# A change to a kernel

A Trainium2 kernel in Tile for eight cores. Each change is traced through the code before it is run; then its result is given, and at the end why.

## The inputs

From the reference program:

~~~python
D_MODEL = 1024
BATCH = 1
SEQ = 512
DEPTH = 1
N_META = 16
BLOCK = 128
PAD = BLOCK - N_META
CHUNK = 64
HG_HEADS = D_MODEL // 128
HG_DK = 128
HG_DV = 128
HG_KDIM = HG_HEADS * HG_DK
HG_WIDTH = HG_HEADS * HG_DV
DA_HEADS = D_MODEL // 128
DA_D = 64
DA_WIDTH = DA_HEADS * 2 * DA_D
ROPE_DIM = DA_D // 4
ROPE_THETA = 500000.0
EPS = 1e-6
PROJ_SIZES = (HG_KDIM, HG_KDIM, HG_WIDTH, HG_WIDTH,
              DA_WIDTH, DA_WIDTH, DA_WIDTH, DA_WIDTH, D_MODEL, D_MODEL)
PROJ_WIDTH = sum(PROJ_SIZES)
kernel_name = "hgrn2_diffattn_gated_hybrid"
_drawn_inputs = setup_float32
def setup_float32(seed: int = 0) -> dict:
    key = jax.random.key(0)
    ks = jax.random.split(key, 14)
    f32 = jnp.float32
    nrm = lambda k, shape, s: jax.random.normal(k, shape, f32) * s
    return {
        "x": nrm(ks[0], (BATCH, SEQ, D_MODEL), 1.0),
        "meta_tokens": nrm(ks[1], (N_META, D_MODEL), 1.0),
        "norm_g": 1.0 + nrm(ks[2], (DEPTH, D_MODEL), 0.02),
        "w_in": nrm(ks[3], (DEPTH, D_MODEL, PROJ_WIDTH), D_MODEL ** -0.5),
        "hg_lb_logits": nrm(ks[4], (DEPTH + 1, HG_KDIM), 0.5),
        "hg_norm_g": 1.0 + nrm(ks[5], (DEPTH, HG_DV), 0.02),
        "da_lambda": nrm(ks[6], (DEPTH, 4, DA_D), 0.1),
        "da_norm_g": 1.0 + nrm(ks[7], (DEPTH, 2 * DA_D), 0.02),
        "w_branch_a": nrm(ks[8], (DEPTH, HG_WIDTH, D_MODEL), HG_WIDTH ** -0.5),
        "w_branch_b": nrm(ks[9], (DEPTH, DA_WIDTH, D_MODEL), DA_WIDTH ** -0.5),
        "w_out": nrm(ks[10], (DEPTH, D_MODEL, D_MODEL), D_MODEL ** -0.5),
        "final_g": 1.0 + nrm(ks[11], (D_MODEL,), 0.02),
    }
def setup_float32(seed=0):
    import zlib
    import numpy as np
    out = dict(_drawn_inputs(seed))
    spreads = {}
    factors = {'norm_g': 3.44, 'hg_norm_g': 8.0, 'da_norm_g': 8.0, 'final_g': 2.827}
    for name, (base, spread) in spreads.items():
        noise = np.random.default_rng([zlib.crc32(name.encode()), seed]).standard_normal(out[name].shape)
        drawn = base * np.exp(spread * noise) if base else spread * noise
        out[name] = __import__('jax').numpy.asarray(drawn.astype(out[name].dtype))
    for name, factor in factors.items():
        out[name] = (out[name] * factor).astype(out[name].dtype)
    return out
def setup_inputs():
    return {k: jnp.asarray(v).astype(jnp.bfloat16) for k, v in setup_float32(0).items()}
~~~

## The kernel

This version passes the check below. Lines that stand in the diff are not repeated here, as marked.

~~~python
import math
import numpy as np
import ml_dtypes
import concourse.bass as bass
from concourse import mybir
F32 = mybir.dt.float32
BF = mybir.dt.bfloat16
ALU = mybir.AluOpType
ACT = mybir.ActivationFunctionType
AX = mybir.AxisListType
D = 1024
EPS = 1e-6
LAM_INIT = 0.8 - 0.6 * math.exp(-0.3 * 0)
GROUPS = [list(range(8))]
LV = 6
def input_shard_spec():
    return {}
def _constants():
    r = np.arange(128)
    neg = np.where(r[None, :] <= r[:, None], 0.0, -1e30).astype(np.float32)
    swap = np.zeros((128, 128), np.float32)
    half = 8
    inv = 500000.0 ** (-np.arange(half, dtype=np.float32) * 2.0 / 16)
    pos = np.arange(528, dtype=np.float32)
    ang = pos[:, None] * inv[None, :].astype(np.float32)
    cos, sin = np.cos(ang), np.sin(ang)
    c = np.ones((128, 528), np.float32)
    s = np.zeros((128, 528), np.float32)
    for b in (0, 64):
        for j in range(half):
            a, e = b + j, b + half + j
            c[a] = cos[:, j]
            c[e] = cos[:, j]
            s[a] = sin[:, j]
            s[e] = -sin[:, j]
            swap[e, a] = 1.0
            swap[a, e] = 1.0
    lm = np.zeros((128, LV, 32), np.float32)
    sp = (r % 32)[:, None]
    tt = np.arange(32)[None, :]
    lm[:, 0] = sp == tt
    for i, h in enumerate((1, 2, 4, 8, 16)):
        lm[:, i + 1] = (sp // (2 * h) == tt // (2 * h)) & ((sp // h) % 2 == 0) & ((tt // h) % 2 == 1)
    c1 = np.concatenate([neg, swap, lm.reshape(128, -1)], 1)
    c2 = np.concatenate([c, s], 1)
    return c1.astype(ml_dtypes.bfloat16), c2.astype(ml_dtypes.bfloat16)
def kernel(tc, ins, outs):
    nc = tc.nc
    x, meta, w_in = ins["x"], ins["meta_tokens"], ins["w_in"]
    out = outs[0]
    c1n, c2n = _constants()
    c1d = nc.inline_tensor(c1n, name="cst_a")
    c2d = nc.inline_tensor(c2n, name="cst_b")
    with (
        tc.sbuf_pool(name="sb", bufs=1) as sb,
        tc.sbuf_pool(name="rot", bufs=2) as rot,
        tc.psum_pool(name="pj", bufs=2) as pjp,
        tc.psum_pool(name="sp", bufs=2) as spp,
        tc.psum_pool(name="op", bufs=2) as opp,
        tc.psum_pool(name="wk", bufs=2) as wkp,
    ):
        def pj():
            return pjp.tile([128, 512], F32, name="pj", tag="pj")
        def wk(shape=(128, 512), dt=F32):
            return wkp.tile(list(shape), dt, name="wk", tag="wk")
        def sp(shape=(128, 512), dt=F32):
            return spp.tile(list(shape), dt, name="sp", tag="sp")
        def op(shape=(128, 512), dt=F32):
            return opp.tile(list(shape), dt, name="op", tag="op")
        xs = [sb.tile([128, D], BF, name=f"x{j}") for j in range(4)]
        mt = sb.tile([128, D], BF, name="mt")
# ... lines 72 to 79 stand in the diff
                                pattern=[[-1, 128]], channel_multiplier=1)
        ident = ident[:]
        mhalf = sb.tile([128, 8], F32, name="mhalf")
        nc.gpsimd.memset(mhalf[:], -0.5)
# ... lines 84 to 97 stand in the diff
        nc.gpsimd.dma_start(out=sm2[3:4, :], in_=ins["da_norm_g"][:, :])
        lamr = sb.tile([128, 256], BF, name="lamr")
        nc.gpsimd.dma_start(
            out=lamr[:], in_=ins["da_lambda"][0].rearrange("a b -> (a b)").unsqueeze(0).to_broadcast([128, 256]))
        load_w("hq")
        load_w("ak")
        c1 = sb.tile([128, 256 + LV * 32], BF, name="c1")
        c2 = sb.tile([128, 1056], BF, name="c2")
        nc.sync.dma_start(out=c2[:], in_=c2d[:, :])
        nc.sync.dma_start(out=c1[:], in_=c1d[:, :])
# ... lines 108 to 114 stand in the diff
        cosT, sinT = c2[:, 0:528], c2[:, 528:1056]
        wA = sb.tile([128, 8, D], BF, name="wA")
        wB = sb.tile([128, 8, D], BF, name="wB")
        wO = sb.tile([128, 8, D], BF, name="wO")
        for t, n in ((wA, "w_branch_a"), (wB, "w_branch_b"), (wO, "w_out")):
            v = ins[n][0].rearrange("(k p) c -> p k c", p=128)
            for q in range(4):
                nc.sync.dma_start(out=t[:, 2 * q:2 * q + 2, :], in_=v[:, 2 * q:2 * q + 2, :])
        xr = sb.tile([64, D], BF, name="xr")
        nc.sync.dma_start(out=xr[:], in_=x[0, bass.ds(pid * 64, 64), :])
        fgr = sb.tile([128, 512], BF, name="fgr")
        for hf_ in range(2):
            nc.sync.dma_start(out=fgr[64 * hf_:64 * hf_ + 64, :],
                              in_=ins["final_g"][512 * hf_:512 * hf_ + 512].unsqueeze(0).to_broadcast([64, 512]))
        warm = sb.tile([128, 1], F32, name="warm")
        nc.scalar.activation(warm[:], mhalf[:, 0:1], ACT.Exp)
        wz = sb.tile([128, 512], BF, name="wz")
# ... lines 132 to 140 stand in the diff
        ss = sb.tile([128, 10], F32, name="ss")
        rs = sb.tile([128, 5], F32, name="rs")
        dgr = sb.tile([128, 5, 128], F32, name="dgr")
# ... lines 144 to 182 stand in the diff
            for k in range(8):
                nc.tensor.matmul(ps[:], wt[n][:, k, :], uT[:, k, :], start=k == 0, stop=k == 7)
                if with_meta:
# ... lines 186 to 197 stand in the diff
        nc.vector.tensor_copy(cols[:, 8:12], pst2[:])
        lbt = sb.tile([128, 4], F32, name="lbt")
        nc.vector.tensor_sub(lbt[:, 0:1], cols[:, 8:9], cols[:, 9:10])
        nc.scalar.activation(lbt[:, 0:1], lbt[:, 0:1], ACT.Tanh, scale=0.5)
        fa, fb, fnb = lbt[:, 1:2], lbt[:, 2:3], lbt[:, 3:4]
        nc.vector.tensor_scalar(fa, lbt[:, 0:1], 0.25, 0.75, ALU.mult, ALU.add)
        nc.vector.tensor_scalar(fb, lbt[:, 0:1], -0.25, 0.25, ALU.mult, ALU.add)
        nc.vector.tensor_scalar(fnb, lbt[:, 0:1], 0.25, -0.25, ALU.mult, ALU.add)
        ps, pm = proj("hf", True)
        th = sb.tile([128, 528], F32, name="th")
        nc.vector.tensor_mul(th[:, 0:16], pm[:], rb[:, 0:16])
        nc.vector.tensor_mul(th[:, 16:528], ps[:], rbs)
        nc.scalar.activation(th[:], th[:], ACT.Tanh, scale=0.5)
        F = {1: sb.tile([128, 528], F32, name="F1")}
        K = {1: sb.tile([128, 528], BF, name="K1")}
        nc.vector.tensor_scalar(F[1][:], th[:], fb, fa, ALU.mult, ALU.add)
        nc.scalar.activation(K[1][:], th[:], ACT.Identity, scale=fnb, bias=fb)
        ps, _ = proj("hq")
        qd = sb.tile([128, 512], BF, name="qd")
        nc.vector.tensor_mul(qd[:], ps[:], rbs)
        Q = {1: sb.tile([128, 512], BF, name="Q1")}
        nc.vector.tensor_mul(Q[1][:], qd[:], F[1][:, 16:528])
        cosr = sb.tile([128, 528], F32, name="cosr")
        sinr = sb.tile([128, 528], F32, name="sinr")
        nc.gpsimd.tensor_mul(cosr[:], rb[:], cosT)
        nc.gpsimd.tensor_mul(sinr[:], rb[:], sinT)
        qk = {}
        kTm = sb.tile([128, 32], BF, name="kTm")
        nc.gpsimd.memset(kTm[:], 0.0)
        for n, scl in (("ak", 1.0), ("aq", 0.125)):
            ps, pm = proj(n, n == "ak")
            w = 528 if n == "ak" else 512
            m0 = w - 512
            a = sb.tile([128, w], BF, name=f"ra_{n}")
            b = sb.tile([128, w], BF, name=f"rb_{n}")
            nc.vector.tensor_mul(b[:, m0:], ps[:], sinr[:, 16:528])
            nc.vector.tensor_mul(a[:, m0:], ps[:], cosr[:, 16:528])
            r = sb.tile([128, w], BF, name=f"rot_{n}")
            psw = wk()
            nc.tensor.matmul(psw[:], swap, b[:, m0:], start=True, stop=False)
            nc.tensor.matmul(psw[:], ident, a[:, m0:], start=False, stop=True)
            nc.scalar.mul(r[:, m0:], psw[:], scl)
            if pm is not None:
                nc.vector.tensor_mul(b[:, 0:16], pm[:], sinr[:, 0:16])
                nc.vector.tensor_mul(a[:, 0:16], pm[:], cosr[:, 0:16])
                psw2 = op([128, 16])
                nc.tensor.matmul(psw2[:], swap, b[:, 0:16], start=True, stop=False)
                nc.tensor.matmul(psw2[:], ident, a[:, 0:16], start=False, stop=True)
                nc.scalar.copy(r[:, 0:16], psw2[:])
            if pm is not None:
                for hh in range(2):
                    pr = slice(64 * hh, 64 * hh + 64)
                    nc.scalar.copy(kTm[pr, 16 * hh:16 * hh + 16], psw2[pr, :])
            qk[n] = r
        qT, kT = qk["aq"], qk["ak"]
        V = sb.tile([128, 5, 256], BF, name="V")
        for rb_ in (0, 2):
            pv = pj()
            for b in range(2):
                for k in range(8):
                    nc.tensor.matmul(pv[:, 256 * b:256 * b + 256], uT[:, k, 128 * (rb_ + b):128 * (rb_ + b) + 128],
                                     wvv[:, k, :], start=k == 0, stop=k == 7)
            for b in range(2):
                nc.scalar.mul(V[:, rb_ + b + 1, :], pv[:, 256 * b:256 * b + 256], rs[:, rb_ + b:rb_ + b + 1])
        pv = wk()
        for k in range(8):
            a = k % 4
            nc.tensor.matmul(pv[32 * a:32 * a + 32, 0:256], uTm[:, k, :], wvv[:, k, :], start=k < 4, stop=k >= 4,
                             tile_position=(0, 32 * a))
        nc.scalar.mul(V[:, 0, :], pv[:, 0:256], rs[:, 4:5])
        AT = sb.tile([128, 4, 512], BF, name="AT")
        for c in range(4):
            nc.gpsimd.memset(AT[:, c, 128 * c:128 * c + 128], 0.0)
        Km = sb.tile([128, 4, 32], BF, name="Km")
        nc.gpsimd.memset(Km[:, :, 0:16], 0.0)
        P = [[sb.tile([128, 128 + 128 * (i + 1)], BF, name=f"P{i}{h}") for h in range(2)] for i in range(4)]
        for i in range(4):
            for h in range(2):
                nc.gpsimd.memset(P[i][h][:, 0:128].rearrange("p (a t) -> p a t", a=4)[:, :, 0:16], 0.0)
        h = 1
        while h < 256:
            nb = F[h].shape[1]
            if h >= 16:
                nb = 512 // h
            off = F[h].shape[1] - nb
            Fh = F[h][:, off:].rearrange("p (b two) -> p b two", two=2)
            F[2 * h] = sb.tile([128, nb // 2], F32, name=f"F{2 * h}")
            (nc.vector if h == 1 else nc.gpsimd).tensor_mul(F[2 * h][:], Fh[:, :, 0], Fh[:, :, 1])
            ko = 0 if h < 16 else (16 if K[h].shape[1] == 528 else 0)
            kv = K[h][:, ko:].rearrange("p (b two h) -> p b two h", two=2, h=h)
            nkb = kv.shape[1]
            K[2 * h] = sb.tile([128, nkb * 2 * h], BF, name=f"K{2 * h}")
            kn = K[2 * h][:].rearrange("p (b two h) -> p b two h", two=2, h=h)
            nc.gpsimd.tensor_mul(kn[:, :, 0, :], kv[:, :, 0, :], Fh[:, :, 1].unsqueeze(2).to_broadcast([128, nkb, h]))
            nc.scalar.copy(kn[:, :, 1, :], kv[:, :, 1, :])
            so = (nb - 512 // h) // 2
            qv = Q[h][:].rearrange("p (b two h) -> p b two h", two=2, h=h)
            Q[2 * h] = sb.tile([128, 512], BF, name=f"Q{2 * h}")
# ... lines 296 to 302 stand in the diff
        Q512 = sb.tile([128, 256], BF, name="Q512")
        nc.vector.tensor_scalar(Q512[:], Q[256][:, 256:512], F[256][:, 0:1], None, ALU.mult)
        gcol = sb.tile([128, 2], F32, name="gcol")
        nc.vector.tensor_scalar(gcol[:, 0:1], cols[:, 10:11], 0.5, None, ALU.mult)
        nc.vector.tensor_scalar(gcol[:, 1:2], cols[:, 11:12], 0.5 * (1.0 - LAM_INIT), None, ALU.mult)
        lamp = sb.tile([128, 2, 64], F32, name="lamp")
        lams = sb.tile([128, 4], F32, name="lams")
        nlam = lams[:, 3:4]
        lr = lamr[:].rearrange("p (a b c) -> p a b c", a=2, b=2)
        nc.vector.tensor_mul(lamp[:], lr[:, :, 0, :], lr[:, :, 1, :])
        nc.vector.tensor_reduce(lams[:, 0:2], lamp[:], axis=AX.X, op=ALU.add)
        nc.scalar.activation(lams[:, 0:2], lams[:, 0:2], ACT.Exp)
        nc.vector.tensor_sub(lams[:, 2:3], lams[:, 1:2], lams[:, 0:1])
        nc.vector.tensor_scalar(lams[:, 3:4], lams[:, 2:3], -LAM_INIT, None, ALU.add)
        sg = sb.tile([128, 8, 2, 64], BF, name="sg")
        sgr = sb.tile([128, 8, 2, 64], BF, name="sgr")
        snd = [sb.tile([128, 8, 64], BF, name=f"snd{n}") for n in "AB"]
        rcv = [sb.tile([128, 8, 64], BF, name=f"rcv{n}") for n in "AB"]
        fo = sb.tile([128, 512], BF, name="fo")
        fin = sb.tile([128, 8, 512], BF, name="fin")
        nm = sb.tile([128, 8, 2], F32, name="nm")
        ls = sb.tile([128, 8, 2], F32, name="ls")
        nc.gpsimd.memset(ls[:], 0.0)
        dg = sb.tile([128, 8, 128], BF, name="dg")
# ... lines 327 to 416 stand in the diff
        pa, pb = sp(), sp()
        lev = [(qd[:], ks(1)), (Q[1][:], ks(1)), (Q[2][:], ks(2)), (Q[4][:], ks(4)), (Q[8][:], ks(8)),
               (Q[16][:], ks(16))]
        for l, (qq, kk) in enumerate(lev):
            for c in range(4):
                for a in range(4):
                    j = 4 * c + a
                    dst = pa if l < 4 else pb
                    o = (l % 4) * 128 + c * 32
                    nc.tensor.matmul(dst[32 * a:32 * a + 32, o:o + 32], kk[:, 32 * j:32 * j + 32],
                                     qq[:, 32 * j:32 * j + 32], start=True, stop=True,
                                     tile_position=(0, 32 * a))
        for c in range(4):
            for a in (0, 2):
                j = 4 * c + a
                nc.tensor.matmul(pb[32 * a:32 * a + 32, 256 + c * 32:288 + c * 32], ks(32)[:, 32 * j:32 * j + 32],
                                 Q[32][:, 32 * j + 32:32 * j + 64], start=True, stop=True,
                                 tile_position=(0, 32 * a))
        ma = sb.tile([128, 4, 4, 32], BF, name="ma")
        mb = sb.tile([128, 2, 4, 32], BF, name="mb")
        for dst, src, l0, nl in ((ma, pa, 0, 4), (mb, pb, 4, 2)):
            nc.vector.tensor_mul(dst[:], src[:, 0:128 * nl].rearrange("p (l c t) -> p l c t", l=nl, c=4),
                                 lmask[:, l0:l0 + nl, :].unsqueeze(2).to_broadcast([128, nl, 4, 32]))
        nc.vector.tensor_add(ma[:, 0:2], ma[:, 0:2], ma[:, 2:4])
        nc.vector.tensor_add(ma[:, 0:2], ma[:, 0:2], mb[:])
        ATd = AT[:].rearrange("p s (t e) -> p (s t) e", e=32)
        for a in range(4):
            pr = slice(32 * a, 32 * a + 32)
            dview = ATd[pr, a::20, :]
            nc.vector.tensor_add(dview, ma[pr, 0], ma[pr, 1])
            if a in (0, 2):
                nc.scalar.copy(ATd[pr, a + 1::20, :], pb[pr, 256:384].rearrange("p (c t) -> p c t", c=4))
        p1, p2, p3 = wk(), wk(), sp()
        nc.tensor.matmul(p1[:, 0:128], ks(128)[:, 0:128], Q[128][:, 128:256], start=True, stop=True)
        nc.tensor.matmul(p1[:, 128:384], K[256][:, 0:128], Q[256][:, 256:512], start=True, stop=True)
        nc.tensor.matmul(p1[:, 384:512], ks(128)[:, 256:384], Q[128][:, 384:512], start=True, stop=True)
        nc.tensor.matmul(p2[:, 0:256], K[256][:, 128:256], Q[256][:, 256:512], start=True, stop=True)
        for c in range(4):
            nc.tensor.matmul(p2[0:64, 256 + 64 * c:320 + 64 * c], ks(64)[:, 128 * c:128 * c + 64],
                             Q[64][:, 128 * c + 64:128 * c + 128], start=True, stop=True)
        nc.tensor.matmul(p3[:, 0:256], Kmb, Q[256][:, 0:256], start=True, stop=True)
        nc.tensor.matmul(p3[:, 256:512], Kmb, Q512[:], start=True, stop=True)
        nc.scalar.copy(AT[:, 0, 128:512], p1[:, 0:384])
        nc.scalar.copy(AT[:, 2, 384:512], p1[:, 384:512])
        nc.scalar.copy(AT[:, 1, 256:512], p2[:, 0:256])
        for c in range(4):
            nc.vector.tensor_copy(AT[0:64, c, 128 * c + 64:128 * c + 128], p2[0:64, 256 + 64 * c:320 + 64 * c])
        ATm = sb.tile([128, 512], BF, name="ATm")
        nc.scalar.copy(ATm[:], p3[:])
        oA = op()
        for i in range(4):
            o = oA[:, 128 * i:128 * i + 128]
# ... lines 469 to 481 stand in the diff
            nc.vector.tensor_mul(zr[:], ps[:], rbs)
            t = rot.tile([128, 512], BF, name="tg", tag="tz")
            nc.scalar.activation(t[:], zr[:], ACT.Tanh, scale=0.5)
            nc.vector.tensor_scalar(sg[:, :, ab, :], t[:].rearrange("p (s f) -> p s f", s=8), 0.5, 0.5, ALU.mult,
                                    ALU.add)
        pair = sb.tile([128, 128], F32, name="pair")
        for a in range(2):
            for b in range(2):
                nc.gpsimd.tensor_copy(pair[64 * a:64 * a + 64, 64 * b:64 * b + 64],
                                      ident[64 * a:64 * a + 64, 64 * a:64 * a + 64])
        m_ = sb.tile([128, 8, 64], BF, name="m")
        mA = sb.tile([128, 8, 64], BF, name="mA")
        mB = sb.tile([128, 8, 64], BF, name="mB")
        def branch(ab, half, dst):
            w = (wA, wB)[ab]
            y = wk([128, 4, 64])
            for d in range(4):
                for k in range(8):
                    c = 128 * (4 * half + d)
                    nc.tensor.matmul(y[:, d, :], w[:, k, c:c + 128], rcv[ab][:, k, :], start=k == 0, stop=k == 7)
            hs = slice(4 * half, 4 * half + 4)
            nc.vector.tensor_mul(dst[:, hs, :], y[:], sgr[:, hs, ab, :])
        with tc.collective(replica_groups=GROUPS, shared_outs=[rcv[0][:], rcv[1][:], sgr[:], fin[:]], sems=4) as cc:
            def swap_rows(dst, src, i):
                inc = cc.remote_dma_broadcast_einops(dst, src, remote_sem=cc.sems[i], rearrange="R p S f -> S p R f")
                cc.wait_inc(cc.sems[i], inc, acquire=[dst])
            swap_rows(rcv[0][:], snd[0][:], 0)
            swap_rows(sgr[:].rearrange("p r a f -> p r (a f)"), sg[:].rearrange("p r a f -> p r (a f)"), 1)
            swap_rows(rcv[1][:], snd[1][:], 2)
            for half in range(2):
                branch(0, half, mA)
            for half in range(2):
                branch(1, half, mB)
                hs = slice(4 * half, 4 * half + 4)
                nc.vector.tensor_add(m_[:, hs, :], mA[:, hs, :], mB[:, hs, :])
            po = wk()
            for k in range(-1, 8):
                for hh in range(2):
                    pr = slice(64 * hh, 64 * hh + 64)
                    cs = slice(512 * hh, 512 * hh + 512)
# ... lines 522 to 528 stand in the diff
            nc.vector.tensor_scalar(fs[:, 1:2], pf[:, 0:1], EPS, None, ALU.add)
            nc.gpsimd.tensor_tensor(out=fs[:, 1:2], in0=fs[:, 1:2], in1=mhalf[:, 0:1], op=ALU.pow)
            nc.vector.scalar_tensor_tensor(fo[:], po[:], fs[:, 1:2], fgr[:], ALU.mult, ALU.mult)
            inc = cc.remote_dma_broadcast_einops(fin[:], fo[:], remote_sem=cc.sems[3], repeat="R p f -> S p R f")
            cc.wait_inc(cc.sems[3], inc, acquire=[fin[:]])
        for hh in range(2):
            eng = nc.sync if hh == 0 else nc.scalar
            eng.dma_start(out=out[0, :, 512 * hh:512 * hh + 512].rearrange("(r p) f -> p r f", p=64),
                          in_=fin[64 * hh:64 * hh + 64, :, :])
~~~

## The check

Each version is built for the chip and then run in the instruction-level simulator with its race detector on. The run must end, and the outputs must be finite and agree with the reference within bounds. A version can fail by a data race, a semaphore race, a deadlock, NaN or inf, wrong values, a read of memory that it has not written, or a refusal by the build. The simulator fills memory that was never written with NaN and refuses most reads of bytes that still belong to an earlier tile. Tile gives a tile its slot at its first write; tiles of one tag take their slots in the order in which the code first writes them, while other ready work may be reordered; a deadlock over slots is found when the kernel is built.

## Change 1, to the kernel above

~~~diff
--- before.py
+++ after.py
@@ -72,8 +72,10 @@
         nc.vector.memset(mt[:], 0.0)
         for j in range(4):
             nc.sync.dma_start(out=xs[j][:], in_=x[0, 128 * j:128 * (j + 1), :])
+        nc.scalar.dma_start(out=mt[:].rearrange("(a p) d -> a p d", a=4)[:, 16:32, :],
+                            in_=meta[:, :].unsqueeze(0).to_broadcast([4, 16, D]))
         sm = sb.tile([8, 128], BF, name="sm")
-        nc.scalar.dma_start(out=sm[:], in_=ins["norm_g"][0, :].rearrange("(k p) -> k p", p=128))
+        nc.gpsimd.dma_start(out=sm[:], in_=ins["norm_g"][0, :].rearrange("(k p) -> k p", p=128))
         ident = sb.tile([128, 128], BF, name="ident")
         nc.gpsimd.memset(ident[:], 0.0)
         nc.gpsimd.affine_select(out=ident[:], in_=ident[:], compare_op=ALU.not_equal, fill=1.0, base=0,
@@ -84,14 +86,14 @@
         pid = nc.sync.partition_id()
         wv = w_in[0].rearrange("(k p) c -> p k c", p=128)
         sec = dict(hq=0, hf=1, hi=2, hz=3, aq=4, ak=5, av=6, az=7, ga=8, gb=9)
-        wt = {n: sb.tile([128, 8, 128], BF, name=f"w_{n}") for n in sec if n not in ("hi", "av")}
+        wt = {n: sb.tile([128, 8, 128], BF, name=f"w_{n}") for n in sec if n not in ("hi", "av", "hz", "az")}
         wvv = sb.tile([128, 8, 256], BF, name="w_v")
+        wzz = sb.tile([128, 8, 256], BF, name="w_z")
         wt["hi"], wt["av"] = wvv[:, :, 0:128], wvv[:, :, 128:256]
+        wt["hz"], wt["az"] = wzz[:, :, 0:128], wzz[:, :, 128:256]
         def load_w(n):
             nc.sync.dma_start(out=wt[n][:, :, :], in_=wv[:, :, bass.ds(pid * 128 + sec[n] * 1024, 128)])
         load_w("hf")
-        for a in range(4):
-            nc.gpsimd.dma_start(out=mt[32 * a + 16:32 * a + 32, :], in_=meta[:, :])
         sm2 = sb.tile([4, 128], BF, name="sm2")
         nc.sync.dma_start(out=sm2[0:2, :], in_=ins["hg_lb_logits"][:, bass.ds(pid * 128, 128)])
         nc.gpsimd.dma_start(out=sm2[2:3, :], in_=ins["hg_norm_g"][:, :])
@@ -108,7 +110,7 @@
         load_w("aq")
         load_w("hi")
         load_w("av")
-        for n in ("hz", "ga", "gb", "az"):
+        for n in ("hz", "az", "ga", "gb"):
             load_w(n)
         neg, swap = c1[:, 0:128], c1[:, 128:256]
         lmask = c1[:, 256:].rearrange("p (l t) -> p l t", l=LV)
@@ -132,9 +134,11 @@
         nc.vector.memset(wz[:], 0.0)
         ones = sb.tile([128, 128], F32, name="ones")
         nc.vector.memset(ones[:], 1.0)
-        pwm = op()
-        for _ in range(5):
-            nc.tensor.matmul(pwm[:], wz[:, 0:128], wz[:], start=True, stop=True)
+        pwm = pj()
+        def keep_warm(n):
+            for _ in range(n):
+                nc.tensor.matmul(pwm[:], wz[:, 0:128], wz[:], start=True, stop=True)
+        keep_warm(4)
         uT = sb.tile([128, 8, 512], BF, name="uT")
         uTm = sb.tile([128, 8, 32], BF, name="uTm")
         cols = sb.tile([128, 12], F32, name="cols")
@@ -144,39 +148,46 @@
         pst = op([128, 8], BF)
         nc.tensor.transpose(pst[:], sm[:], ident[0:8, 0:8])
         nc.vector.tensor_copy(cols[:, 0:8], pst[:])
-        NA = 512
-        NV = 5
-        def tpose(j):
+        def tpose(j, nv):
             pt = (wk, sp)[j % 2]([128, 8, 128], BF)
             for k in range(8):
                 nc.tensor.transpose(pt[:, k, :], xs[j][:, 128 * k:128 * k + 128], ident)
             c = slice(128 * j, 128 * j + 128)
-            nc.vector.tensor_mul(uT[:, 0:NV, c], pt[:, 0:NV, :],
-                                 cols[:, 0:NV].unsqueeze(2).to_broadcast([128, NV, 128]))
-            for k in range(NV, 8):
+            nc.vector.tensor_mul(uT[:, 0:nv, c], pt[:, 0:nv, :],
+                                 cols[:, 0:nv].unsqueeze(2).to_broadcast([128, nv, 128]))
+            for k in range(nv, 8):
                 nc.scalar.activation(uT[:, k, c], pt[:, k, :], ACT.Copy, scale=cols[:, k:k + 1])
-        def stats(src, j):
-            junk = rot.tile([128, 512], BF, name="jk1", tag="jk1")
-            junk2 = rot.tile([128, 512], BF, name="jk2", tag="jk2")
-            s0, s1 = ss[:, 2 * j:2 * j + 1], ss[:, 2 * j + 1:2 * j + 2]
-            nc.scalar.activation(junk[:], src[:, 0:NA], ACT.Square, scale=1.0 / 32, accum_out=s0)
-            nc.vector.tensor_tensor_reduce(junk2[:], src[:, NA:], src[:, NA:], 1.0 / D, EPS, ALU.mult, ALU.add, s1)
-        def rstd(j):
-            s0, s1 = ss[:, 2 * j:2 * j + 1], ss[:, 2 * j + 1:2 * j + 2]
-            nc.gpsimd.tensor_add(s0, s0, s1)
+        def stats(src, j, on_act):
+            junk = sb.tile([128, D], BF, name=f"jk{j}")
+            s0 = ss[:, j:j + 1]
+            if on_act:
+                nc.scalar.activation(junk[:], src[:], ACT.Square, scale=1.0 / 32, accum_out=s0)
+                nc.gpsimd.tensor_scalar(s0, s0, EPS, None, ALU.add)
+            else:
+                nc.vector.tensor_tensor_reduce(junk[:], src[:], src[:], 1.0 / D, EPS, ALU.mult, ALU.add, s0)
             nc.gpsimd.tensor_tensor(out=rs[:, j:j + 1], in0=s0, in1=mhalf[:, 0:1], op=ALU.pow)
-            nc.vector.tensor_scalar(dgr[:, j, :], ident, rs[:, j:j + 1], None, ALU.mult)
-        for j in range(4):
-            tpose(j)
-        pt = op([128, 8, 32], BF)
-        for k in range(8):
-            nc.tensor.transpose(pt[:, k, :], mt[0:32, 128 * k:128 * k + 128], ident[0:32, 0:32])
-        nc.vector.tensor_mul(uTm[:], pt[:], cols[:, 0:8].unsqueeze(2).to_broadcast([128, 8, 32]))
-        for j in range(4):
-            stats(xs[j], j)
-            rstd(j)
-        stats(mt, 4)
-        rstd(4)
+        with tc.manual_schedule(engines={mybir.EngineType.Activation, mybir.EngineType.DVE, mybir.EngineType.PE}):
+            stats(xs[0], 0, True)
+            tpose(0, 8)
+            keep_warm(1)
+            stats(mt, 4, True)
+            tpose(1, 6)
+            keep_warm(1)
+            pt = op([128, 8, 32], BF)
+            for k in range(8):
+                nc.tensor.transpose(pt[:, k, :], mt[0:32, 128 * k:128 * k + 128], ident[0:32, 0:32])
+            stats(xs[1], 1, True)
+            tpose(2, 6)
+            keep_warm(1)
+            tpose(3, 6)
+            keep_warm(3)
+            stats(xs[2], 2, True)
+            nc.vector.tensor_mul(uTm[:], pt[:], cols[:, 0:8].unsqueeze(2).to_broadcast([128, 8, 32]))
+            stats(xs[3], 3, False)
+            for j in (0, 4, 1, 2, 3):
+                nc.vector.tensor_scalar(dgr[:, j, :], ident, rs[:, j:j + 1], None, ALU.mult)
+        rsh = sb.tile([128, 5], F32, name="rsh")
+        nc.gpsimd.tensor_scalar(rsh[:], rs[:], 0.5, None, ALU.mult)
         def proj(n, with_meta=False):
             ps = pj()
             pm = op([128, 16]) if with_meta else None
@@ -186,12 +197,12 @@
                     nc.tensor.matmul(pm[:], wt[n][:, k, :], uTm[:, k, 16:32], start=k == 0, stop=k == 7)
             return ps, pm
         rb = sb.tile([128, 528], F32, name="rb")
-        prb, prm = sp(), op([128, 32])
+        prb, prm = sp(), wk([128, 32])
         for j in range(4):
             nc.tensor.matmul(prb[:, 128 * j:128 * j + 128], ones[:], dgr[:, j, :], start=True, stop=True)
         nc.tensor.matmul(prm[:], ones[0:32, :], dgr[0:32, 4, 0:32], start=True, stop=True)
+        nc.scalar.copy(rb[:, 0:16], prm[:, 16:32])
         nc.scalar.copy(rb[:, 16:528], prb[:])
-        nc.scalar.copy(rb[:, 0:16], prm[:, 16:32])
         rbs = rb[:, 16:528]
         pst2 = op([128, 4], BF)
         nc.tensor.transpose(pst2[:], sm2[:], ident[0:4, 0:4])
@@ -296,7 +307,7 @@
             qn = Q[2 * h][:].rearrange("p (b two h) -> p b two h", two=2, h=h)
             nc.vector.tensor_mul(qn[:, :, 1, :], qv[:, :, 1, :],
                                  Fh[:, so:, 0].unsqueeze(2).to_broadcast([128, 256 // h, h]))
-            nc.scalar.copy(qn[:, :, 0, :], qv[:, :, 0, :])
+            nc.vector.tensor_copy(qn[:, :, 0, :], qv[:, :, 0, :])
             h *= 2
         nc.gpsimd.tensor_copy(Km[:, :, 16:32], K[16][:, 0:16].unsqueeze(1).to_broadcast([128, 4, 16]))
         Kmb = Km[:].rearrange("p a t -> p (a t)")
@@ -327,90 +338,30 @@
         ob = sb.tile([128, 2, 512], BF, name="ob")
         stt = sb.tile([128, 2, 4], F32, name="stt")
         dd = sb.tile([128, 2, 4, 128], BF, name="dd")
-        rsqd = 128.0 ** -0.5
-        def head_norm(o, br, i):
+        zz = sb.tile([128, 4, 256], BF, name="zz")
+        for rb_ in (0, 2):
+            pz = pj()
+            tz = rot.tile([128, 2, 256], BF, name="tz", tag="tz")
+            for b in range(2):
+                t_ = slice(128 * (rb_ + b), 128 * (rb_ + b) + 128)
+                for k in range(8):
+                    nc.tensor.matmul(pz[:, 256 * b:256 * b + 256], uT[:, k, t_], wzz[:, k, :], start=k == 0,
+                                     stop=k == 7)
+                nc.scalar.activation(tz[:, b, :], pz[:, 256 * b:256 * b + 256], ACT.Tanh,
+                                     scale=rsh[:, rb_ + b:rb_ + b + 1])
+            nc.vector.scalar_tensor_tensor(zz[:, rb_:rb_ + 2, :], tz[:], 1.0,
+                                           pz[:].rearrange("p (b c) -> p b c", b=2), ALU.add, ALU.mult)
+        def finish(o, T, br, i):
             junk = rot.tile([128, 128], BF, name="junk", tag="junk")
             q_ = slice(128 * i, 128 * i + 128)
             st = stt[:, br, i:i + 1]
-            nc.scalar.activation(junk[:], o, ACT.Square, scale=rsqd, accum_out=st)
-            nc.vector.tensor_copy(ob[:, br, q_], o)
+            nc.scalar.activation(junk[:], o, ACT.Square, scale=128.0 ** -0.5, accum_out=st)
             nc.gpsimd.tensor_scalar(st, st, EPS, None, ALU.add)
             nc.gpsimd.tensor_tensor(out=st, in0=st, in1=mhalf[:, 0:1], op=ALU.pow)
-            nc.vector.tensor_scalar(dd[:, br, i, :], ident, st, None, ALU.mult)
-        def gate(T, br, z, i0, n):
-            sl = slice(128 * i0, 128 * (i0 + n))
-            nc.vector.scalar_tensor_tensor(snd[br][:, 2 * i0:2 * (i0 + n), :].rearrange("p s f -> p (s f)"), T,
-                                           gcol[:, br:br + 1], z[:, sl], ALU.mult, ALU.mult)
-        def silu_part(n, name):
-            ps, _ = proj(n)
-            zr = rot.tile([128, 512], F32, name="zr", tag="zr")
-            nc.vector.tensor_mul(zr[:], ps[:], rbs)
-            t = rot.tile([128, 512], BF, name="tz", tag="tz")
-            nc.scalar.activation(t[:], zr[:], ACT.Tanh, scale=0.5)
-            z = sb.tile([128, 512], BF, name=name)
-            nc.vector.scalar_tensor_tensor(z[:], t[:], 1.0, zr[:], ALU.add, ALU.mult)
-            return z
-        zB = silu_part("az", "zB")
-        def attn_block(i):
-            nk = 128 * (i + 1)
-            q_ = slice(128 * i, 128 * i + 128)
-            off = 0 if i == 3 else 16
-            Ss = [sp(), sp()]
-            o = op([128, 4, 128])
-            mc = [o[:, 3, 16 * h:16 * h + 16] if i == 3 else Ss[h][:, 0:16] for h in range(2)]
-            if i == 3:
-                nc.tensor.matmul(o[:, 3, 0:32], qT[:, q_], kTm[:], start=True, stop=True)
-            else:
-                for h in range(2):
-                    hp = slice(64 * h, 64 * h + 64)
-                    nc.tensor.matmul(mc[h], qT[hp, q_], kT[hp, 0:16], start=True, stop=True)
-            for h in range(2):
-                hp = slice(64 * h, 64 * h + 64)
-                nc.tensor.matmul(Ss[h][:, off:off + nk], qT[hp, q_], kT[hp, 16:16 + nk], start=True, stop=False)
-            for h in range(2):
-                nc.tensor.matmul(Ss[h][:, off + nk - 128:off + nk], ident, neg, start=False, stop=True)
-            for h in range(2):
-                S, mcols = Ss[h], mc[h]
-                idx = 2 * i + h
-                if i < 3:
-                    nc.vector.tensor_reduce(nm[:, idx, 0:1], S[:, 0:nk + 16], axis=AX.X, op=ALU.max, negate=True)
-                    nc.scalar.activation(P[i][h][:, 112:128 + nk], S[:, 0:nk + 16], ACT.Exp, bias=nm[:, idx, 0:1],
-                                         accum_out=ls[:, idx, 0:1])
-                else:
-                    nc.vector.tensor_reduce(nm[:, idx, 1:2], mcols, axis=AX.X, op=ALU.max, negate=True)
-                    nc.vector.tensor_reduce(nm[:, idx, 0:1], S[:], axis=AX.X, op=ALU.max, negate=True)
-                    nc.vector.tensor_tensor(nm[:, idx, 0:1], nm[:, idx, 0:1], nm[:, idx, 1:2], op=ALU.min)
-                    nc.scalar.activation(P[i][h][:, 112:128], mcols, ACT.Exp, bias=nm[:, idx, 0:1],
-                                         accum_out=ls[:, idx, 1:2])
-                    nc.scalar.activation(P[i][h][:, 128:640], S[:], ACT.Exp, bias=nm[:, idx, 0:1],
-                                         accum_out=ls[:, idx, 0:1])
-                    nc.vector.tensor_add(ls[:, idx, 0:1], ls[:, idx, 0:1], ls[:, idx, 1:2])
-                pm_ = P[i][h][:, 0:128].rearrange("p (a t) -> p a t", a=4)
-                nc.gpsimd.tensor_copy(pm_[:, 0:3, 16:32], pm_[:, 3:4, 16:32].to_broadcast([128, 3, 16]))
-                nc.vector.reciprocal(ls[:, idx, 0:1], ls[:, idx, 0:1])
-                if h == 0:
-                    nc.vector.tensor_scalar(dg[:, idx, :], ident, ls[:, idx, 0:1], None, ALU.mult)
-                else:
-                    nc.vector.tensor_scalar(dg[:, idx, :], ident, ls[:, idx, 0:1], nlam, ALU.mult, ALU.mult)
-            PTs = sb.tile([128, 128 * (i + 2)], BF, name=f"PT{i}")
-            pt = wk()
-            for b in range(i + 1, -1, -1):
-                tgt = pt[:, 128 * b:128 * b + 128] if b < 4 else o[:, 2, :]
-                for h in range(2):
-                    l_ = P[i][h][:, 128 * b:128 * b + 128]
-                    nc.tensor.matmul(tgt, l_, dg[:, 2 * i + h, :], start=h == 0, stop=h == 1)
-            nb = min(4, i + 2)
-            nc.scalar.copy(PTs[:, 0:128 * nb], pt[:, 0:128 * nb])
-            if i == 3:
-                nc.vector.tensor_copy(PTs[:, 512:640], o[:, 2, :])
-            for b in range(i + 2):
-                nc.tensor.matmul(o[:, 0, :], PTs[:, 128 * b:128 * b + 128], V[:, b, 128:256], start=b == 0,
-                                 stop=b == i + 1)
-            head_norm(o[:, 0, :], 1, i)
-            nc.tensor.matmul(o[:, 1, :], ob[:, 1, q_], dd[:, 1, i, :], start=True, stop=True)
-            return o
-        for i in (3, 2, 1, 0):
-            gate(attn_block(i)[:, 1, :], 1, zB, i, 1)
+            nc.vector.tensor_mul(ob[:, br, q_], o, zz[:, i, 128 * br:128 * br + 128])
+            nc.vector.tensor_scalar(dd[:, br, i, :], ident, st, rs[:, i:i + 1], ALU.mult, ALU.mult)
+            nc.tensor.matmul(T, ob[:, br, q_], dd[:, br, i, :], start=True, stop=True)
+            nc.scalar.mul(snd[br][:, 2 * i:2 * i + 2, :].rearrange("p s f -> p (s f)"), T, gcol[:, br:br + 1])
         def ks(hh):
             t = K[hh]
             return t[:, t.shape[1] - 512:]
@@ -469,13 +420,68 @@
             nc.tensor.matmul(o, ATm[:, 128 * i:128 * i + 128], V[:, 0, 0:128], start=True, stop=False)
             for s in range(i + 1):
                 nc.tensor.matmul(o, AT[:, s, 128 * i:128 * i + 128], V[:, s + 1, 0:128], start=False, stop=s == i)
-        zA = silu_part("hz", "zA")
-        TA = op()
+        TA = wk()
         for i in range(4):
             q_ = slice(128 * i, 128 * i + 128)
-            head_norm(oA[:, q_], 0, i)
-            nc.tensor.matmul(TA[:, q_], ob[:, 0, q_], dd[:, 0, i, :], start=True, stop=True)
-        gate(TA[:], 0, zA, 0, 4)
+            finish(oA[:, q_], TA[:, q_], 0, i)
+        def attn_block(i):
+            nk = 128 * (i + 1)
+            q_ = slice(128 * i, 128 * i + 128)
+            off = 0 if i == 3 else 16
+            Ss = [sp(), sp()]
+            o = op([128, 4, 128])
+            mc = [o[:, 3, 16 * h:16 * h + 16] if i == 3 else Ss[h][:, 0:16] for h in range(2)]
+            if i == 3:
+                nc.tensor.matmul(o[:, 3, 0:32], qT[:, q_], kTm[:], start=True, stop=True)
+            else:
+                for h in range(2):
+                    hp = slice(64 * h, 64 * h + 64)
+                    nc.tensor.matmul(mc[h], qT[hp, q_], kT[hp, 0:16], start=True, stop=True)
+            for h in range(2):
+                hp = slice(64 * h, 64 * h + 64)
+                nc.tensor.matmul(Ss[h][:, off:off + nk], qT[hp, q_], kT[hp, 16:16 + nk], start=True, stop=False)
+            for h in range(2):
+                nc.tensor.matmul(Ss[h][:, off + nk - 128:off + nk], ident, neg, start=False, stop=True)
+            for h in range(2):
+                S, mcols = Ss[h], mc[h]
+                idx = 2 * i + h
+                if i < 3:
+                    nc.vector.tensor_reduce(nm[:, idx, 0:1], S[:, 0:nk + 16], axis=AX.X, op=ALU.max, negate=True)
+                    nc.scalar.activation(P[i][h][:, 112:128 + nk], S[:, 0:nk + 16], ACT.Exp, bias=nm[:, idx, 0:1],
+                                         accum_out=ls[:, idx, 0:1])
+                else:
+                    nc.vector.tensor_reduce(nm[:, idx, 1:2], mcols, axis=AX.X, op=ALU.max, negate=True)
+                    nc.vector.tensor_reduce(nm[:, idx, 0:1], S[:], axis=AX.X, op=ALU.max, negate=True)
+                    nc.vector.tensor_tensor(nm[:, idx, 0:1], nm[:, idx, 0:1], nm[:, idx, 1:2], op=ALU.min)
+                    nc.scalar.activation(P[i][h][:, 112:128], mcols, ACT.Exp, bias=nm[:, idx, 0:1],
+                                         accum_out=ls[:, idx, 1:2])
+                    nc.scalar.activation(P[i][h][:, 128:640], S[:], ACT.Exp, bias=nm[:, idx, 0:1],
+                                         accum_out=ls[:, idx, 0:1])
+                    nc.vector.tensor_add(ls[:, idx, 0:1], ls[:, idx, 0:1], ls[:, idx, 1:2])
+                pm_ = P[i][h][:, 0:128].rearrange("p (a t) -> p a t", a=4)
+                nc.gpsimd.tensor_copy(pm_[:, 0:3, 16:32], pm_[:, 3:4, 16:32].to_broadcast([128, 3, 16]))
+                nc.vector.reciprocal(ls[:, idx, 0:1], ls[:, idx, 0:1])
+                if h == 0:
+                    nc.vector.tensor_scalar(dg[:, idx, :], ident, ls[:, idx, 0:1], None, ALU.mult)
+                else:
+                    nc.vector.tensor_scalar(dg[:, idx, :], ident, ls[:, idx, 0:1], nlam, ALU.mult, ALU.mult)
+            PTs = sb.tile([128, 128 * (i + 2)], BF, name=f"PT{i}")
+            pt = wk()
+            for b in range(i + 1, -1, -1):
+                tgt = pt[:, 128 * b:128 * b + 128] if b < 4 else o[:, 2, :]
+                for h in range(2):
+                    l_ = P[i][h][:, 128 * b:128 * b + 128]
+                    nc.tensor.matmul(tgt, l_, dg[:, 2 * i + h, :], start=h == 0, stop=h == 1)
+            nb = min(4, i + 2)
+            nc.scalar.copy(PTs[:, 0:128 * nb], pt[:, 0:128 * nb])
+            if i == 3:
+                nc.vector.tensor_copy(PTs[:, 512:640], o[:, 2, :])
+            for b in range(i + 2):
+                nc.tensor.matmul(o[:, 0, :], PTs[:, 128 * b:128 * b + 128], V[:, b, 128:256], start=b == 0,
+                                 stop=b == i + 1)
+            finish(o[:, 0, :], o[:, 1, :], 1, i)
+        for i in (3, 2, 1, 0):
+            attn_block(i)
         for ab, n in enumerate(("ga", "gb")):
             ps, _ = proj(n)
             zr = rot.tile([128, 512], F32, name="zr", tag="zr")
@@ -522,7 +528,7 @@
                     l_, r_ = (ident[0:64, 0:64], xr[:, cs]) if k < 0 else (m_[:, k, :], wO[:, k, cs])
                     nc.tensor.matmul(po[pr, :], l_, r_, start=k < 0, stop=k == 7, tile_position=(0, 64 * hh))
             fs = sb.tile([128, 2], F32, name="fs")
-            junk = rot.tile([128, 512], BF, name="jk3", tag="jk1")
+            junk = rot.tile([128, 512], BF, name="jk3", tag="tz")
             nc.scalar.activation(junk[:], po[:], ACT.Square, scale=1.0 / 32, accum_out=fs[:, 0:1])
             pf = wk([128, 2])
             nc.tensor.matmul(pf[:, 0:1], pair[:], fs[:, 0:1], start=True, stop=True)
~~~

### Trace

1. Hunks in order.
   - The meta load becomes one ACT-queue DMA into `mt`, and `sm` moves to the Pool queue.
   - `w_z` joins hz and az, and the load order changes.
   - `pwm` moves from tag op to pj, with `keep_warm`.
   - Statistics use whole rows with five `jk{j}` tiles, inside `manual_schedule`. `rsh` is new.
   - `prm` moves from op to wk, and the two `rb` copies swap.
   - A Q copy moves from ACT to DVE.
   - `zz` is token-major. `zz` and `finish` replace `head_norm`, `gate` and `silu_part`.
   - Attention moves after branch A, and `TA` moves to wk.
   - `jk3` takes tag tz.

2. Meta load. The old code issued four DMAs, `out=mt[32 * a + 16:32 * a + 32, :]`, each with partitions in dim 0. The new destination is `mt[:].rearrange("(a p) d -> a p d", a=4)[:, 16:32, :]`. Its dims are a (4, step 32 partitions), p (16, step 1 partition) and d (1024 elements of 2 bytes). The source repeats with step 0, which is harmless for a source; the shapes [4, 16, 1024] agree. The question is which partition trip (a=0, p=1) reaches.

3. The Trainium skill's DMA page answers that for an SBUF side whose non-leading dim steps whole partitions. The DGE takes the partition from dim 0 alone and applies later steps inside that partition's row; it names the same `(k p) f` form, and says the result builds and runs but lands in unrelated bytes. By that rule:
   - (a=0, p=0) goes to partition 16, bytes 0 to 2047 of `mt`, which is right.
   - (a=0, p=1) goes to partition 16 at byte 2048, past the 2048-byte row of `mt`.
   - (a=1, p=8) goes to partition 48 at byte 16384.
   - (a=3, p=15) goes to partition 112 at byte 30720.

   Rows 17 to 31 of each 32-row group would keep the zeros of `nc.vector.memset(mt[:], 0.0)`. No later line writes `mt`. No shape register is visible here, so the page's exemption is not shown to apply.

4. Consequence. The transposes read `mt[0:32, ...]` into `uTm`, and `proj(..., True)` reads `uTm[:, k, 16:32]`. Fifteen of sixteen meta tokens would be zero. Their `ss` would be EPS, so `rs` is about 1000 and finite; K and V of those tokens would be wrong without NaN. The overrun of about 30 KiB also crosses other tiles on partitions 16, 48, 80 and 112. If the simulator walks the pattern flat instead, rows 16 to 31 fill correctly and this step has no effect; the page's measurement is on the chip.

5. Weights. `load_w` writes `wt["hz"]` and `wt["az"]`, which are the two halves of `wzz`. The `zz` matmuls read `wzz[:, k, :]`, all 256 columns. Column range `128 * br` is hz for br=0 and az for br=1, so the branches match.

6. Slots up to `rb`.
   - pj: `pwm`, hf, then hq takes the slot of `pwm` after its last warm matmul.
   - wk: tpose 0, tpose 2, then `prm`, which waits for DVE and ACT to finish with tpose 0.
   - sp: tpose 1, tpose 3, `prb`.
   - op: `pst`, `pt`, `pst2`, hf's `pm`.

   Each bf16 [128, 8, 128] tile is 2048 bytes, one bank. `pwm` is never read.

7. Could the manual order lock? The PE runs tpose 0, 1, meta, 2, 3. ACT runs square 0, square mt, tpose 1's k=6 and 7, square 1, tpose 2 and 3, square 2. DVE runs the four multiplies, `uTm`, stats 3, then `dgr`. `dgr` waits for Pool's pow, which waits only for the sums. `cols[:, 0:8]` is copied before the block. Every edge points forward in each list.

8. Statistics. ACT squares with scale 1/32, so the sum is over x²/1024, and Pool adds EPS. DVE's form carries `1.0 / D, EPS` itself. Columns j=0 to 4 of `ss` are each written before pow reads them; `rsh` reads all five `rs` columns afterwards.

9. `zz`. For `rb_`=0: b=0 fills columns 0 to 255 over k=0..7, then b=1 fills 256 to 511. The second `start=True` clears the bank's bits after group 0 closed, so no partial sum is lost. ACT reads half 0 in the bank that the PE then writes; Tile serializes two engines on one bank. `tz` is 1024 bytes. The scalar_tensor_tensor has one PSUM input, `pz`. Trip `rb_`=2 uses rs columns 2 and 3.

10. `finish`. `ob` is o times (tanh + 1) times raw z per token, and `dd` carries `st` and `rs[:, i]`, both fp32 pointers. `ob.T @ dd` gives channels by tokens, and the 0.5 of silu is already in `gcol`. For i=3, `snd` slots 6 and 7 are filled; i=0 fills 0 and 1. The algebra equals the removed gate.

11. Later slots. wk: `p1`, `p2`, then `TA` after the `p1` copies, then `pt`. sp: `pa`, `pb`, `p3`, then two `Ss` per block. op: `oA`, then one `o` per block. Each new tile waits for one whose readers come earlier, so no cycle of slots forms.

12. Space. Removed: 4096 bytes of jk1 and jk2, and 2048 of `zA` and `zB`. Added: 10240 of `jk`, 2048 of `zz`, 32 of `rsh`. Summing every tile with padding gives about 206,600 bytes against about 208 KiB, which leaves about 6 KiB. The `jk3` tile, 1024 bytes under tz, matches that slot.

13. The Q copy on DVE reads and writes SBUF bf16 with the same views. `prm` is read at columns 16 to 31, which the [128, 32] matmul wrote. These places hold.

14. Weighing. The gating algebra, slots and schedule all close; only the single meta DMA stays open. By the DMA page it leaves fifteen meta rows zero on every schedule, so finite wrong values are the likeliest failure. The overrun could show first as a race or out-of-bounds access. A pass remains possible if the simulator takes partitions from later dims. The forecast is wrong values, with real doubt.

Verdict before the run: it gives wrong values (chance of passing: 46 in 100).

### Result

The version read memory that it had not written, or went out of bounds.

~~~text
concourse.bass_interp.WorkerFailure: Worker process crashed during simulation: 1 (exit code 1), 2 (exit code 1), 3 (exit code 1), 4 (exit code 1), 5 (exit code 1), 6 (exit code 1), 7 (exit code 1), 8 (exit code 1)
Worker 1 raised ValueError: mt_116: access pattern [[32768, 4], [1, 16384]] at element offset 16384, with 2-byte elements, spans bytes [0, 32768) of each partition, counted from the tensor's first byte there, but the tensor's bytes there are [0, 2048). On trn2 a run past the end does not wrap into the next partition: it lands on whatever is allocated after the tensor in the same one. Keep the access inside the tensor, or allocate one tensor that covers the whole range
(The other workers' errors are in this exception's `raised`, and on stderr.)
~~~

## Trying a fix

Step 3 of the trace found this fault: the new meta load carries 32-partition groups in dim 0 and rows in a later dim. `mt_116` is `mt`; `[32768, 4]` is the four groups, element offset 16384 is partition 16 times 1024, and `[1, 16384]` is 16 rows run along one partition, bytes [0, 32768) against 2048. The repair gives each group its own DMA, rows in dim 0, still on the ACT queue.

~~~diff
--- before.py
+++ after.py
@@ -73,6 +73,6 @@
         for j in range(4):
             nc.sync.dma_start(out=xs[j][:], in_=x[0, 128 * j:128 * (j + 1), :])
-        nc.scalar.dma_start(out=mt[:].rearrange("(a p) d -> a p d", a=4)[:, 16:32, :],
-                            in_=meta[:, :].unsqueeze(0).to_broadcast([4, 16, D]))
+        for a in range(4):
+            nc.scalar.dma_start(out=mt[32 * a + 16:32 * a + 32, :], in_=meta[:, :])
         sm = sb.tile([8, 128], BF, name="sm")
         nc.gpsimd.dma_start(out=sm[:], in_=ins["norm_g"][0, :].rearrange("(k p) -> k p", p=128))
~~~

Each of the four destinations now has 16 partitions in dim 0 and one row of 1024 elements, inside the 2048 bytes of `mt`, and every row that the old form filled is filled. No tile is added, so the space total of about 206,600 bytes stands. The remaining risk is a second fault in the manual schedule, the slots or `finish` that the early stop hid; the trace found none there. Chance of passing: 79 in 100.

The patched version passed the check.

The pass confirms that the meta load was the only fault the check met, and that the slots, manual schedule and `finish` hold in the simulator; the patched version was not run on a chip. The patch cures the fault: the partition is again dim 0 of each destination. It gives up the merge of four DMAs into one and keeps the move to the ACT queue. The printed lines show no other place to mend.

## Why change 1 failed

The Trainium skill's DMA page gives the rule that decides: an SBUF-side DMA pattern takes its partition from dim 0 only, and later steps stay inside that partition's row. Before the change these lines were protected by `mt[32 * a + 16:32 * a + 32, :]`, whose dim 0 is the partition. A chip would be harmed: the page reports, measured on trn2 from ACT too, that such runs land in whatever follows the tensor. Which tiles would be overwritten is not run.

The trace in hindsight. Steps 2 and 3 hold. Step 14 went wrong: "finite wrong values are the likeliest failure". It treated the missing rows as the first symptom, though by step 3 the access leaves its tensor at the DMA itself, before any transpose reads `mt`, and the check refuses an access out of bounds. Ranking by what is met first gives that refusal.

Step 4's "wrong without NaN" was also unsupported, since 30720 stray bytes on each of four partitions enter tiles it never identified. Its flat-walk branch, repeated in step 14 as a way to pass, let a forecast of 46 in 100 rest on a reading that the quoted page rules out for the chip.

Two small statements were false without bearing on the result. Step 6 has `prm` wait for ACT as well as DVE, but `tpose(0, 8)` leaves ACT no column of that tile to read. Step 9 says that trip `rb_`=2 uses `rs` columns, but the code reads `rsh`. The trace named no second fault, and the pass of the patched version, which changes the meta load alone, bears that out.

To carry over. When several SBUF DMAs are merged into one through a `rearrange` that splits the partitions, check that dim 0 alone walks them and compare the remaining dims' byte span with the tile's row; an overrun there is met at the DMA, before any wrong value.
